# A change to a kernel

A Trainium2 kernel in Tile. Each change is traced through the code before it is run; then its result is given, and at the end why.

## The inputs

From the reference program:

~~~python
D_MODEL = 1024
BATCH = 1
SEQ = 2048
DEPTH = 1
D_MIX = D_MODEL
D_A = D_MIX // 2
D_B = D_MIX - D_A
CHUNK = 128
H_A = 4
HD_A = D_A // H_A
H_B = 4
HD_B = D_B // H_B
CONV_W = 31
D_FF = 4 * D_MODEL
IN_COLS = 2 * D_A + 2 * D_B
EPS = 1e-6
kernel_name = "hybrid_sgu_conformer_conv_block"
_drawn_inputs = setup_inputs
def setup_inputs(seed: int = 0) -> dict:
    key = jax.random.key(seed)
    ks = jax.random.split(key, 20)
    f32 = jnp.float32
    nrm = lambda k, shape, scale: jax.random.normal(k, shape, f32) * scale
    return {
        "x": jax.random.normal(ks[0], (BATCH, SEQ, D_MODEL), f32),
        "norm1_g": 1.0 + nrm(ks[1], (DEPTH, D_MODEL), 0.05),
        "w_in": nrm(ks[2], (DEPTH, D_MODEL, IN_COLS), D_MODEL ** -0.5),
        "sgu_ln_g": 1.0 + nrm(ks[3], (DEPTH, D_A), 0.05),
        "sgu_ln_b": nrm(ks[4], (DEPTH, D_A), 0.02),
        "sgu_w": nrm(ks[5], (DEPTH, H_A, CHUNK, CHUNK), CHUNK ** -0.5),
        "sgu_b": 1.0 + nrm(ks[6], (DEPTH, H_A, CHUNK), 0.1),
        "conv_w": nrm(ks[7], (DEPTH, CONV_W, D_B), CONV_W ** -0.5),
        "conv_b": nrm(ks[8], (DEPTH, D_B), 0.02),
        "conv_ln_g": 1.0 + nrm(ks[9], (DEPTH, D_B), 0.05),
        "conv_ln_b": nrm(ks[10], (DEPTH, D_B), 0.02),
        "w_out": nrm(ks[11], (DEPTH, D_MIX, D_MODEL), D_MIX ** -0.5),
        "norm2_g": 1.0 + nrm(ks[12], (DEPTH, D_MODEL), 0.05),
        "w_ff1": nrm(ks[13], (DEPTH, D_MODEL, D_FF), D_MODEL ** -0.5),
        "w_ff2": nrm(ks[14], (DEPTH, D_FF, D_MODEL), D_FF ** -0.5),
        "final_g": 1.0 + nrm(ks[15], (D_MODEL,), 0.05),
    }
def setup_inputs(seed=0):
    import zlib
    import numpy as np
    out = dict(_drawn_inputs(seed))
    spreads = {}
    factors = {'sgu_ln_g': 4.247,
     'sgu_ln_b': 24.792,
     'conv_b': 4.045,
     'conv_ln_b': 7.055,
     'conv_ln_g': 3.636,
     'sgu_b': 2.922}
    for name, (base, spread) in spreads.items():
        noise = np.random.default_rng([zlib.crc32(name.encode()), seed]).standard_normal(out[name].shape)
        drawn = base * np.exp(spread * noise) if base else spread * noise
        out[name] = __import__('jax').numpy.asarray(drawn.astype(out[name].dtype))
    for name, factor in factors.items():
        out[name] = (out[name] * factor).astype(out[name].dtype)
    return out
~~~

## The kernel

This version passes the check below.

~~~python
from contextlib import ExitStack
import concourse.bass as bass
import concourse.tile as tile
from concourse import mybir
from concourse.masks import make_identity
from concourse._compat import with_exitstack
F32 = mybir.dt.float32
F32R = mybir.dt.float32r
BF16 = mybir.dt.bfloat16
AF = mybir.ActivationFunctionType
ALU = mybir.AluOpType
P = 128
D = 1024
S = 2048
NB = 4
TB = 512
KD = D // P
NF = 32
TAPS = 31
HALO = TAPS - 1
EPS = 1e-6
V_G1, V_G2, V_LNG, V_LNB, V_CB, V_CG, V_CBE = 0, 8, 16, 20, 24, 28, 32
V_CW = 36
NV = V_CW + 4 * TAPS
@with_exitstack
def hybrid_block_kernel(
    ctx: ExitStack,
    tc: tile.TileContext,
    x: bass.AP,
    xt: bass.AP,
    w_ct: bass.AP,
    w_v: bass.AP,
    w_o: bass.AP,
    w_1: bass.AP,
    w_2: bass.AP,
    sgu_wt: bass.AP,
    sgu_b: bass.AP,
    vecs: bass.AP,
    final_g: bass.AP,
    out: bass.AP,
):
    nc = tc.nc
    const = ctx.enter_context(tc.tile_pool(name="const", bufs=1))
    main = ctx.enter_context(tc.tile_pool(name="main", bufs=31))
    t2 = ctx.enter_context(tc.tile_pool(name="t2", bufs=12))
    resid = ctx.enter_context(tc.tile_pool(name="resid", bufs=8))
    gpool = ctx.enter_context(tc.tile_pool(name="gpool", bufs=6))
    small = ctx.enter_context(tc.tile_pool(name="small", bufs=4))
    ps_mm = ctx.enter_context(tc.tile_pool(name="ps_mm", bufs=4, space=bass.MemoryType.PSUM))
    ps_cv = ctx.enter_context(tc.tile_pool(name="ps_cv", bufs=2, space=bass.MemoryType.PSUM))
    ps_tp = ctx.enter_context(tc.tile_pool(name="ps_tp", bufs=2, space=bass.MemoryType.PSUM))
    def big(name, dtype=F32):
        return main.tile([P, 1024], dtype, tag="big", name=name)
    def tmp(name, dtype=F32):
        return t2.tile([P, 512], dtype, tag="tmp", name=name)
    def mm_tile(name):
        return ps_mm.tile([P, 512], F32, tag="mm", name=name)
    def tp_tile(name):
        return ps_tp.tile([P, 512], F32, tag="tp", name=name)
    def split(src, hi, lo):
        nc.scalar.copy(hi, src)
        nc.gpsimd.tensor_tensor(lo, src, hi.bitcast(F32), op=ALU.subtract)
    def load_split(ap, name):
        raw = big(f"{name}_raw")
        nc.sync.dma_start(raw, ap)
        hi = big(f"{name}_hi", F32R)
        lo = big(f"{name}_lo", F32R)
        split(raw, hi, lo)
        return hi, lo
    def mm3(ps, terms):
        n = len(terms)
        for i, ((lh, ll), (rh, rl)) in enumerate(terms):
            nc.tensor.matmul(ps, lh, rh, start=(i == 0), stop=False)
            nc.tensor.matmul(ps, lh, rl, start=False, stop=False)
            nc.tensor.matmul(ps, ll, rh, start=False, stop=(i == n - 1))
    def pair(hl, sl):
        return hl[0][:, sl], hl[1][:, sl]
    ident = const.tile([P, P], F32, name="ident")
    make_identity(nc, ident)
    ones = const.tile([P, P], F32, name="ones")
    nc.vector.memset(ones, 1.0)
    nhalf = const.tile([P, 4], F32, name="nhalf")
    nc.vector.memset(nhalf, -0.5)
    vec = const.tile([P, NV], F32, name="vec")
    nc.sync.dma_start(vec, vecs)
    def v(off, j):
        return vec[:, off + j:off + j + 1]
    r1 = const.tile([P, 16], F32, name="r1")
    def rsqrt(dst, src, mul):
        ve = small.tile([P, 4], F32, tag="ve", name="ve")
        n = dst.shape[1]
        nc.vector.tensor_scalar(ve[:, :n], src, mul, EPS, op0=ALU.mult, op1=ALU.add)
        nc.gpsimd.tensor_tensor(dst, ve[:, :n], nhalf[:, :n], op=ALU.pow)
    def sumsq(dst, src):
        junk = t2.tile([P, 1024], BF16, tag="tmp", name="junk")
        nc.scalar.activation(junk, src, AF.Square, accum_out=dst)
    def norm1_stats(b):
        ss = small.tile([P, 4], F32, tag="ss", name="ss1")
        for i in range(4):
            xin = big("xin")
            nc.sync.dma_start(xin, x[(4 * b + i) * P:(4 * b + i + 1) * P, :])
            sumsq(ss[:, i:i + 1], xin)
        rsqrt(r1[:, 4 * b:4 * b + 4], ss, 1.0 / D)
    def make_h(b):
        ps = tp_tile("rbc")
        for i in range(4):
            dg = small.tile([P, P], F32, tag="dg", name="dg")
            nc.vector.tensor_scalar_mul(dg, ident, r1[:, 4 * b + i:4 * b + i + 1])
            nc.tensor.matmul(ps[:, i * P:(i + 1) * P], ones, dg, start=True, stop=True)
        h = []
        for kp in range(4):
            xk = big("xt")
            nc.sync.dma_start(xk, xt[b, kp].rearrange("p a t -> p (a t)"))
            hi, lo = big("h_hi", F32R), big("h_lo", F32R)
            for a in range(2):
                sl = slice(a * 512, a * 512 + 512)
                hf = tmp("hf")
                nc.vector.scalar_tensor_tensor(
                    hf, xk[:, sl], v(V_G1, 2 * kp + a), ps, op0=ALU.mult, op1=ALU.mult)
                split(hf, hi[:, sl], lo[:, sl])
                h.append((hi[:, sl], lo[:, sl]))
        return h
    def proj_cols(h, col, name):
        w = load_split(w_ct[col].rearrange("p k c -> p (k c)"), f"w{col}")
        ps = mm_tile(name)
        mm3(ps, [(pair(w, slice(k * P, k * P + P)), h[k]) for k in range(KD)])
        return ps
    prev_g = [None] * 4
    def stage_g(b, h, mix):
        for j in range(4):
            pg = proj_cols(h, 12 + j, "pg")
            sg = tmp("sg")
            nc.scalar.activation(sg, pg, AF.Sigmoid)
            pv = proj_cols(h, 8 + j, "pv")
            g = gpool.tile([P, HALO + TB], F32, tag="g", name="g")
            if b == 0:
                nc.gpsimd.memset(g[:, :HALO], 0.0)
            else:
                nc.gpsimd.tensor_copy(g[:, :HALO], prev_g[j][:, TB:])
            nc.vector.tensor_tensor(g[:, HALO:], pv, sg, op=ALU.mult)
            prev_g[j] = g
            conv(b, j, g, mix)
    def conv(b, j, g, mix):
        acc = ps_cv.tile([P, 512], F32, tag="cv", name="acc")
        c = tmp("c")
        cw = V_CW + j * TAPS
        nc.vector.tensor_scalar(
            acc, g[:, 0:TB], vec[:, cw:cw + 1], v(V_CB, j), op0=ALU.mult, op1=ALU.add)
        for k in range(1, TAPS):
            nc.vector.scalar_tensor_tensor(
                c if k == TAPS - 1 else acc, g[:, k:k + TB], vec[:, cw + k:cw + k + 1], acc,
                op0=ALU.mult, op1=ALU.add)
        pt = tp_tile("ct")
        st = small.tile([P, 4, 6], F32, tag="st", name="st")
        mv = small.tile([P, 4, 2], F32, tag="mv", name="mv")
        rs = small.tile([P, 4], F32, tag="rs", name="rs")
        ch = tmp("ch")
        for i in range(4):
            nc.tensor.transpose(pt[:, i * P:(i + 1) * P], c[:, i * P:(i + 1) * P], ident)
        for i in range(4):
            nc.vector.bn_stats(st[:, i, :], pt[:, i * P:(i + 1) * P])
            nc.vector.bn_aggr(mv[:, i, :], st[:, i, :])
        rsqrt(rs, mv[:, :, 1], 1.0)
        for i in range(4):
            nc.vector.tensor_scalar(
                ch[:, i * P:(i + 1) * P], pt[:, i * P:(i + 1) * P], mv[:, i, 0:1], rs[:, i:i + 1],
                op0=ALU.subtract, op1=ALU.mult)
        pb = tp_tile("cb")
        for i in range(4):
            nc.tensor.transpose(pb[:, i * P:(i + 1) * P], ch[:, i * P:(i + 1) * P], ident)
        y = tmp("y")
        nc.scalar.activation(y, pb, AF.Silu, scale=v(V_CG, j), bias=v(V_CBE, j))
        split(y, *mix[4 + j])
    def stage_v(b, h, mix):
        wv = []
        for kp in range(4):
            w = load_split(w_v[kp].rearrange("p a c -> p (a c)"), "wv")
            wv += [pair(w, slice(0, 512)), pair(w, slice(512, 1024))]
        vh = []
        for i in range(4):
            ps = mm_tile("pvv")
            mm3(ps, [((h[k][0][:, i * P:(i + 1) * P], h[k][1][:, i * P:(i + 1) * P]), wv[k])
                     for k in range(KD)])
            gv = tmp("gv")
            nc.scalar.activation(gv, ps, AF.Gelu)
            st = small.tile([P, 6], F32, tag="vst", name="vst")
            mv = small.tile([P, 2], F32, tag="vmv", name="vmv")
            rs = small.tile([P, 1], F32, tag="vrs", name="vrs")
            nc.vector.bn_stats(st, gv)
            nc.vector.bn_aggr(mv, st)
            rsqrt(rs, mv[:, 1:2], 1.0)
            vn = tmp("vn")
            nc.vector.tensor_scalar(
                vn, gv, mv[:, 0:1], rs, op0=ALU.subtract, op1=ALU.mult)
            vh.append(vn)
        for j in range(4):
            pu = proj_cols(h, j, "pu")
            u = tmp("u")
            nc.scalar.activation(u, pu, AF.Gelu)
            pm = tp_tile("sgu")
            for i in range(4):
                nc.tensor.matmul(
                    pm[:, i * P:(i + 1) * P], vh[i][:, j * P:(j + 1) * P], wt[:, j, :],
                    start=True, stop=True)
            pm3 = pm.rearrange("p (c t) -> p c t", t=P)
            nc.vector.scalar_tensor_tensor(
                pm3, pm3, v(V_LNG, j), cbias[:, j:j + 1, :].to_broadcast([P, 4, P]),
                op0=ALU.mult, op1=ALU.add)
            a = tmp("a")
            nc.vector.tensor_tensor(a, pm, u, op=ALU.mult)
            split(a, *mix[j])
    def mix_tiles():
        m = []
        for _ in range(4):
            hi, lo = big("m_hi", F32R), big("m_lo", F32R)
            for a in range(2):
                sl = slice(a * 512, a * 512 + 512)
                m.append((hi[:, sl], lo[:, sl]))
        return m
    def stage_o(b, mix):
        x2 = []
        for i in range(4):
            t = resid.tile([P, D], F32, tag="x2", name="x2")
            nc.sync.dma_start(t, x[(4 * b + i) * P:(4 * b + i + 1) * P, :])
            x2.append(t)
        for dh in range(2):
            wo = []
            for kp in range(4):
                w = load_split(w_o[dh, kp].rearrange("p a c -> p (a c)"), "wo")
                wo += [pair(w, slice(0, 512)), pair(w, slice(512, 1024))]
            for i in range(4):
                ps = mm_tile("po")
                mm3(ps, [((mix[k][0][:, i * P:(i + 1) * P], mix[k][1][:, i * P:(i + 1) * P]), wo[k])
                         for k in range(KD)])
                xs = x2[i][:, dh * 512:dh * 512 + 512]
                nc.vector.tensor_tensor(xs, ps, xs, op=ALU.add)
        return x2
    def stage_h(x2):
        h2 = []
        for i in range(4):
            ss = small.tile([P, 1], F32, tag="ss2", name="ss2")
            r2 = small.tile([P, 1], F32, tag="r2", name="r2")
            sumsq(ss, x2[i])
            rsqrt(r2, ss, 1.0 / D)
            t = big("h2")
            nc.scalar.activation(t, x2[i], AF.Copy, scale=r2)
            h2.append(t)
        ht = []
        for kp in range(4):
            hi, lo = big("h2_hi", F32R), big("h2_lo", F32R)
            for a in range(2):
                k = 2 * kp + a
                sl = slice(a * 512, a * 512 + 512)
                ps = tp_tile("ht")
                for i in range(4):
                    nc.tensor.transpose(
                        ps[:, i * P:(i + 1) * P], h2[i][:, k * P:(k + 1) * P], ident)
                nc.scalar.activation(hi[:, sl], ps, AF.Copy, scale=v(V_G2, k))
                nc.vector.scalar_tensor_tensor(
                    lo[:, sl], ps, v(V_G2, k), hi[:, sl].bitcast(F32),
                    op0=ALU.mult, op1=ALU.subtract)
                ht.append((hi[:, sl], lo[:, sl]))
        return ht
    CH = 2
    def load_w1(c):
        return [load_split(w_1[c * CH + f].rearrange("p k c -> p (k c)"), "w1") for f in range(CH)]
    def load_w2(c):
        return [load_split(w_2[c * CH + f], "w2") for f in range(CH)]
    def stage_f(half, x2s, hts):
        nchunk = NF // CH
        w1 = load_w1(0)
        for c in range(nchunk):
            w2 = load_w2(c)
            ft = []
            for t in range(2):
                fhi, flo = big("f_hi", F32R), big("f_lo", F32R)
                fk = []
                for f in range(CH):
                    ps = mm_tile("pf")
                    mm3(ps, [(pair(w1[f], slice(k * P, k * P + P)), hts[t][k]) for k in range(KD)])
                    r = tmp("r")
                    nc.scalar.activation(r, ps, AF.Relu)
                    fq = tmp("fq")
                    nc.vector.scalar_tensor_tensor(fq, ps, 0.0, r, op0=ALU.max, op1=ALU.mult)
                    sl = slice(f * 512, f * 512 + 512)
                    split(fq, fhi[:, sl], flo[:, sl])
                    fk.append((fhi[:, sl], flo[:, sl]))
                ft.append(fk)
            if c + 1 < nchunk:
                w1 = load_w1(c + 1)
            for t in range(2):
                for i in range(4):
                    for dh in range(2):
                        ps = mm_tile("py")
                        ds = slice(dh * 512, dh * 512 + 512)
                        mm3(ps, [(pair(ft[t][f], slice(i * P, (i + 1) * P)), pair(w2[f], ds))
                                 for f in range(CH)])
                        xs = x2s[t][i][:, ds]
                        nc.vector.tensor_tensor(xs, ps, xs, op=ALU.add)
                    if c == nchunk - 1:
                        finish(2 * half + t, i, x2s[t][i])
    def finish(b, i, x3):
        ss = small.tile([P, 1], F32, tag="ss3", name="ss3")
        r3 = small.tile([P, 1], F32, tag="r3", name="r3")
        sumsq(ss, x3)
        rsqrt(r3, ss, 1.0 / D)
        o = big("o")
        nc.vector.scalar_tensor_tensor(o, x3, r3, fg, op0=ALU.mult, op1=ALU.mult)
        nc.sync.dma_start(out[(4 * b + i) * P:(4 * b + i + 1) * P, :], o)
    norm1_stats(0)
    hs = {0: make_h(0)}
    wt = const.tile([P, 4, P], F32, name="wt")
    nc.sync.dma_start(wt, sgu_wt.rearrange("h s t -> s h t"))
    nc.gpsimd.affine_select(
        out=wt, in_=wt, pattern=[[0, 4], [1, P]], compare_op=ALU.is_ge, fill=0.0,
        base=0, channel_multiplier=-1)
    cbias = const.tile([P, 4, P], F32, name="cbias")
    nc.sync.dma_start(cbias, sgu_b.unsqueeze(0).to_broadcast([P, 4, P]))
    for j in range(4):
        ps = tp_tile("rowsum")
        nc.tensor.matmul(ps[:, :P], ones, wt[:, j, :], start=True, stop=True)
        nc.vector.scalar_tensor_tensor(
            cbias[:, j, :], ps[:, :P], v(V_LNB, j), cbias[:, j, :], op0=ALU.mult, op1=ALU.add)
    fg = const.tile([P, D], F32, name="fg")
    nc.sync.dma_start(fg, final_g.unsqueeze(0).to_broadcast([P, D]))
    for half in range(2):
        b0, b1 = 2 * half, 2 * half + 1
        if half:
            norm1_stats(b0)
            hs[b0] = make_h(b0)
        mix0 = mix_tiles()
        stage_g(b0, hs[b0], mix0)
        stage_v(b0, hs[b0], mix0)
        norm1_stats(b1)
        hs[b1] = make_h(b1)
        mix1 = mix_tiles()
        stage_g(b1, hs[b1], mix1)
        xa = stage_o(b0, mix0)
        stage_v(b1, hs[b1], mix1)
        h2a = stage_h(xa)
        xb = stage_o(b1, mix1)
        h2b = stage_h(xb)
        stage_f(half, [xa, xb], [h2a, h2b])
_INS = ["x", "xt", "w_ct", "w_v", "w_o", "w_1", "w_2", "sgu_wt", "sgu_b", "vecs", "final_g"]
def kernel(x, norm1_g, w_in, sgu_ln_g, sgu_ln_b, sgu_w, sgu_b, conv_w, conv_b,
           conv_ln_g, conv_ln_b, w_out, norm2_g, w_ff1, w_ff2, final_g):
    import numpy as np
    import concourse.bacc as bacc
    from concourse.bass_utils import run_bass_kernel_spmd
    def c(a):
        return np.ascontiguousarray(a)
    xs = np.asarray(x)[0]
    wi, wo = np.asarray(w_in)[0], np.asarray(w_out)[0]
    w1, w2 = np.asarray(w_ff1)[0], np.asarray(w_ff2)[0]
    def cols(a):
        return np.asarray(a)[0].reshape(-1, P).T
    cw = np.asarray(conv_w)[0].reshape(TAPS, 4, P).transpose(2, 1, 0).reshape(P, 4 * TAPS)
    arrays = {
        "x": c(xs),
        "xt": c(xs.reshape(NB, TB, 4, 2, P).transpose(0, 2, 4, 3, 1)),
        "w_ct": c(wi.reshape(KD, P, 16, P).transpose(2, 1, 0, 3)),
        "w_v": c(wi[:, 512:1024].reshape(4, 2, P, 512).transpose(0, 2, 1, 3)),
        "w_o": c(wo.reshape(4, 2, P, 2, 512).transpose(3, 0, 2, 1, 4)),
        "w_1": c(w1.reshape(KD, P, NF, P).transpose(2, 1, 0, 3)),
        "w_2": c(w2.reshape(NF, P, D)),
        "sgu_wt": c(np.asarray(sgu_w)[0].transpose(0, 2, 1)),
        "sgu_b": c(np.asarray(sgu_b)[0]),
        "vecs": c(np.concatenate(
            [cols(a) for a in (norm1_g, norm2_g, sgu_ln_g, sgu_ln_b, conv_b, conv_ln_g, conv_ln_b)]
            + [cw], axis=1)),
        "final_g": c(final_g),
    }
    nc = bacc.Bacc("TRN2", target_bir_lowering=False, num_devices=1)
    args, ins = [], {}
    for name in _INS:
        a = arrays[name]
        ins[f"in_{name}"] = a
        args.append(nc.dram_tensor(f"in_{name}", a.shape, mybir.dt.from_np(a.dtype), kind="ExternalInput").ap())
    o = nc.dram_tensor("out_0", (S, D), F32, kind="ExternalOutput").ap()
    with tile.TileContext(nc) as tc:
        hybrid_block_kernel(tc, *args, o)
    r = run_bass_kernel_spmd(nc, [ins], core_ids=[0])
    return r.results[0]["out_0"].reshape(1, S, D)
~~~

## The check

Each version is built for the chip and then run in the instruction-level simulator with its race detector on. The run must end, and the outputs must be finite and agree with the reference within bounds. A version can fail by a data race, a semaphore race, a deadlock, NaN or inf, wrong values, a read of memory that it has not written, or a refusal by the build. The simulator fills memory that was never written with NaN and refuses most reads of bytes that still belong to an earlier tile. Tile gives a tile its slot at its first write; tiles of one tag take their slots in the order in which the code first writes them, while other ready work may be reordered; a deadlock over slots is found when the kernel is built. The race detector takes semaphore waits and drains, with what follows from them, as order. Queue order serves between TensorE's matmuls and transposes, except in the row-tile case below; on another engine it does not order a compute instruction's write after an earlier compute instruction's read, whatever the distance. It also counts as data races, when nothing orders them, two engines on one PSUM bank and 32-partition quadrant, reads included; two matmuls from different row tiles of one tiling mode into one bank and quadrant; and two Pool instructions in which different Q7 cores both read or both write the same 16 partitions, the cores being counted from each operand's start partition. A wait on an engine's compute instruction covers its earlier compute instructions. Most reads of SBUF or PSUM bytes last written under another tensor's name are refused, padding included.

## Change 1, to the kernel above

~~~diff
--- before.py
+++ after.py
@@ -20,8 +20,19 @@
 HALO = TAPS - 1
 EPS = 1e-6
 V_G1, V_G2, V_LNG, V_LNB, V_CB, V_CG, V_CBE = 0, 8, 16, 20, 24, 28, 32
-V_CW = 36
+V_FG = 36
+V_CW = 44
 NV = V_CW + 4 * TAPS
+CH = 2
+W_SLOTS = 10
+R_SLOTS = 2
+A_SLOTS = 22
+G_SLOTS = 6
+T_SLOTS = 9
+AHEAD = 5
+BG = 7
+BG_F = 3
+CONV_LAG = 2
 @with_exitstack
 def hybrid_block_kernel(
     ctx: ExitStack,
@@ -36,167 +47,234 @@
     sgu_wt: bass.AP,
     sgu_b: bass.AP,
     vecs: bass.AP,
-    final_g: bass.AP,
     out: bass.AP,
 ):
     nc = tc.nc
     const = ctx.enter_context(tc.tile_pool(name="const", bufs=1))
-    main = ctx.enter_context(tc.tile_pool(name="main", bufs=31))
-    t2 = ctx.enter_context(tc.tile_pool(name="t2", bufs=12))
+    wpool = ctx.enter_context(tc.tile_pool(name="wpool", bufs=W_SLOTS))
+    rpool = ctx.enter_context(tc.tile_pool(name="rpool", bufs=R_SLOTS))
+    act = ctx.enter_context(tc.tile_pool(name="act", bufs=A_SLOTS))
     resid = ctx.enter_context(tc.tile_pool(name="resid", bufs=8))
-    gpool = ctx.enter_context(tc.tile_pool(name="gpool", bufs=6))
+    gpool = ctx.enter_context(tc.tile_pool(name="gpool", bufs=G_SLOTS))
+    t2 = ctx.enter_context(tc.tile_pool(name="t2", bufs=T_SLOTS))
     small = ctx.enter_context(tc.tile_pool(name="small", bufs=4))
     ps_mm = ctx.enter_context(tc.tile_pool(name="ps_mm", bufs=4, space=bass.MemoryType.PSUM))
     ps_cv = ctx.enter_context(tc.tile_pool(name="ps_cv", bufs=2, space=bass.MemoryType.PSUM))
     ps_tp = ctx.enter_context(tc.tile_pool(name="ps_tp", bufs=2, space=bass.MemoryType.PSUM))
-    def big(name, dtype=F32):
-        return main.tile([P, 1024], dtype, tag="big", name=name)
     def tmp(name, dtype=F32):
         return t2.tile([P, 512], dtype, tag="tmp", name=name)
     def mm_tile(name):
         return ps_mm.tile([P, 512], F32, tag="mm", name=name)
     def tp_tile(name):
         return ps_tp.tile([P, 512], F32, tag="tp", name=name)
+    def act_pair(name):
+        return (act.tile([P, 1024], F32R, tag="act", name=f"{name}_hi"),
+                act.tile([P, 1024], F32R, tag="act", name=f"{name}_lo"))
     def split(src, hi, lo):
         nc.scalar.copy(hi, src)
         nc.gpsimd.tensor_tensor(lo, src, hi.bitcast(F32), op=ALU.subtract)
-    def load_split(ap, name):
-        raw = big(f"{name}_raw")
-        nc.sync.dma_start(raw, ap)
-        hi = big(f"{name}_hi", F32R)
-        lo = big(f"{name}_lo", F32R)
-        split(raw, hi, lo)
-        return hi, lo
+    def halves(pair):
+        return [(pair[0][:, a * 512:a * 512 + 512], pair[1][:, a * 512:a * 512 + 512])
+                for a in range(2)]
     def mm3(ps, terms):
         n = len(terms)
         for i, ((lh, ll), (rh, rl)) in enumerate(terms):
             nc.tensor.matmul(ps, lh, rh, start=(i == 0), stop=False)
             nc.tensor.matmul(ps, lh, rl, start=False, stop=False)
             nc.tensor.matmul(ps, ll, rh, start=False, stop=(i == n - 1))
-    def pair(hl, sl):
+    def cut(hl, sl):
         return hl[0][:, sl], hl[1][:, sl]
+    def blk(hl, k):
+        return cut(hl, slice(k * P, k * P + P))
+    def col_ap(c):
+        return w_ct[c].rearrange("p k c -> p (k c)")
+    stream = []
+    order_g = [c for j in range(4) for c in (12 + j, 8 + j)]
+    def plan_g():
+        stream.extend(col_ap(c) for c in order_g)
+    def plan_v():
+        stream.extend(w_v[kp].rearrange("p a c -> p (a c)") for kp in range(4))
+        stream.extend(col_ap(j) for j in range(4))
+    def plan_o():
+        stream.extend(w_o[d].rearrange("p k c -> p (k c)") for d in range(KD))
+    def plan_f():
+        for c in range(NF // CH):
+            stream.extend(w_1[c * CH + f].rearrange("p k c -> p (k c)") for f in range(CH))
+            stream.extend(w_2[c * CH + f] for f in range(CH))
+    loaded = []
+    taken = [0]
+    def prefetch(n):
+        while len(loaded) < min(taken[0] + n, len(stream)):
+            hi = wpool.tile([P, 1024], F32R, tag="w", name="w_hi")
+            lo = wpool.tile([P, 1024], F32R, tag="w", name="w_lo")
+            raw = rpool.tile([P, 1024], F32, tag="raw", name="raw")
+            nc.sync.dma_start(raw, stream[len(loaded)])
+            split(raw, hi, lo)
+            loaded.append((hi, lo))
+    def next_w():
+        prefetch(AHEAD)
+        taken[0] += 1
+        return loaded[taken[0] - 1]
     ident = const.tile([P, P], F32, name="ident")
     make_identity(nc, ident)
     ones = const.tile([P, P], F32, name="ones")
     nc.vector.memset(ones, 1.0)
-    nhalf = const.tile([P, 4], F32, name="nhalf")
+    nhalf = const.tile([P, 1], F32, name="nhalf")
     nc.vector.memset(nhalf, -0.5)
     vec = const.tile([P, NV], F32, name="vec")
     nc.sync.dma_start(vec, vecs)
     def v(off, j):
         return vec[:, off + j:off + j + 1]
-    r1 = const.tile([P, 16], F32, name="r1")
-    def rsqrt(dst, src, mul):
+    def rsqrt(dst, src, mul, ve):
+        nc.vector.tensor_scalar(ve, src, mul, EPS, op0=ALU.mult, op1=ALU.add)
+        nc.gpsimd.tensor_tensor(dst, ve, nhalf.to_broadcast(list(dst.shape)), op=ALU.pow)
+    waiting, chains, tails = [], [], []
+    def conv_chain(j, g, done):
+        acc = ps_cv.tile([P, 512], F32, tag="cv", name="acc")
+        cw = V_CW + j * TAPS
+        nc.vector.tensor_scalar(
+            acc, g[:, 0:TB], vec[:, cw:cw + 1], v(V_CB, j), op0=ALU.mult, op1=ALU.add)
+        yield
+        c = None
+        for k in range(1, TAPS):
+            if k == TAPS - 1:
+                c = tmp("c")
+            nc.vector.scalar_tensor_tensor(
+                acc if c is None else c, g[:, k:k + TB], vec[:, cw + k:cw + k + 1], acc,
+                op0=ALU.mult, op1=ALU.add)
+            yield
+        tails.append([CONV_LAG, conv_tail(j, c, done)])
+    def conv_tail(j, c, done):
+        pt = tp_tile("ct")
+        st = small.tile([P, 4, 6], F32, tag="st", name="st")
+        mv = small.tile([P, 4, 2], F32, tag="mv", name="mv")
+        rs = small.tile([P, 4], F32, tag="rs", name="rs")
         ve = small.tile([P, 4], F32, tag="ve", name="ve")
-        n = dst.shape[1]
-        nc.vector.tensor_scalar(ve[:, :n], src, mul, EPS, op0=ALU.mult, op1=ALU.add)
-        nc.gpsimd.tensor_tensor(dst, ve[:, :n], nhalf[:, :n], op=ALU.pow)
-    def sumsq(dst, src):
-        junk = t2.tile([P, 1024], BF16, tag="tmp", name="junk")
-        nc.scalar.activation(junk, src, AF.Square, accum_out=dst)
+        ch = tmp("ch")
+        for i in range(4):
+            nc.tensor.transpose(pt[:, i * P:(i + 1) * P], c[:, i * P:(i + 1) * P], ident)
+        for i in range(4):
+            nc.vector.bn_stats(st[:, i, :], pt[:, i * P:(i + 1) * P])
+            nc.vector.bn_aggr(mv[:, i, :], st[:, i, :])
+        rsqrt(rs, mv[:, :, 1], 1.0, ve)
+        for i in range(4):
+            nc.vector.tensor_scalar(
+                ch[:, i * P:(i + 1) * P], pt[:, i * P:(i + 1) * P], mv[:, i, 0:1], rs[:, i:i + 1],
+                op0=ALU.subtract, op1=ALU.mult)
+        yield
+        pb = tp_tile("cb")
+        for i in range(4):
+            nc.tensor.transpose(pb[:, i * P:(i + 1) * P], ch[:, i * P:(i + 1) * P], ident)
+        y = gpool.tile([P, HALO + TB], F32, tag="g", name="y")
+        nc.scalar.activation(y[:, :TB], pb, AF.Silu, scale=v(V_CG, j), bias=v(V_CBE, j))
+        done(j, y[:, :TB])
+    def step(n):
+        for t in list(tails):
+            t[0] -= 1
+            if t[0] <= 0:
+                if next(t[1], 0) == 0:
+                    tails.remove(t)
+        for _ in range(n):
+            while len(chains) < 2 and waiting:
+                chains.append(waiting.pop(0))
+            if not chains:
+                return
+            ch = chains.pop(0)
+            if next(ch, 0) != 0:
+                chains.append(ch)
+    def flush():
+        while waiting or chains or tails:
+            step(BG)
     def norm1_stats(b):
         ss = small.tile([P, 4], F32, tag="ss", name="ss1")
-        for i in range(4):
-            xin = big("xin")
+        ve = small.tile([P, 4], F32, tag="ve", name="ve")
+        r1 = small.tile([P, 4], F32, tag="r1", name="r1")
+        for i in range(4):
+            xin = rpool.tile([P, 1024], F32, tag="raw", name="xin")
             nc.sync.dma_start(xin, x[(4 * b + i) * P:(4 * b + i + 1) * P, :])
-            sumsq(ss[:, i:i + 1], xin)
-        rsqrt(r1[:, 4 * b:4 * b + 4], ss, 1.0 / D)
+            junk = t2.tile([P, 1024], BF16, tag="tmp", name="junk")
+            nc.scalar.activation(junk, xin, AF.Square, accum_out=ss[:, i:i + 1])
+        rsqrt(r1, ss, 1.0 / D, ve)
+        return r1
+    def spread(r):
+        ps = tp_tile("rbc")
+        dg = tmp("dg")
+        for i in range(4):
+            nc.vector.tensor_scalar_mul(dg[:, i * P:(i + 1) * P], ident, r[:, i:i + 1])
+        nc.tensor.matmul(ps, ones, dg, start=True, stop=True)
+        return ps
     def make_h(b):
-        ps = tp_tile("rbc")
-        for i in range(4):
-            dg = small.tile([P, P], F32, tag="dg", name="dg")
-            nc.vector.tensor_scalar_mul(dg, ident, r1[:, 4 * b + i:4 * b + i + 1])
-            nc.tensor.matmul(ps[:, i * P:(i + 1) * P], ones, dg, start=True, stop=True)
+        ps = spread(norm1_stats(b))
         h = []
         for kp in range(4):
-            xk = big("xt")
-            nc.sync.dma_start(xk, xt[b, kp].rearrange("p a t -> p (a t)"))
-            hi, lo = big("h_hi", F32R), big("h_lo", F32R)
-            for a in range(2):
-                sl = slice(a * 512, a * 512 + 512)
+            for a, hl in enumerate(halves(act_pair("h"))):
                 hf = tmp("hf")
+                nc.sync.dma_start(hf, xt[b, kp, :, a, :])
                 nc.vector.scalar_tensor_tensor(
-                    hf, xk[:, sl], v(V_G1, 2 * kp + a), ps, op0=ALU.mult, op1=ALU.mult)
-                split(hf, hi[:, sl], lo[:, sl])
-                h.append((hi[:, sl], lo[:, sl]))
+                    hf, hf, v(V_G1, 2 * kp + a), ps, op0=ALU.mult, op1=ALU.mult)
+                split(hf, *hl)
+                h.append(hl)
         return h
-    def proj_cols(h, col, name):
-        w = load_split(w_ct[col].rearrange("p k c -> p (k c)"), f"w{col}")
+    def proj_cols(h, name):
+        w = next_w()
         ps = mm_tile(name)
-        mm3(ps, [(pair(w, slice(k * P, k * P + P)), h[k]) for k in range(KD)])
+        mm3(ps, [(blk(w, k), h[k]) for k in range(KD)])
         return ps
-    prev_g = [None] * 4
-    def stage_g(b, h, mix):
+    prev = [None] * 4
+    def stage_g(b, h, done):
         for j in range(4):
-            pg = proj_cols(h, 12 + j, "pg")
+            pg = proj_cols(h, "pg")
             sg = tmp("sg")
             nc.scalar.activation(sg, pg, AF.Sigmoid)
-            pv = proj_cols(h, 8 + j, "pv")
+            step(BG)
+            pv = proj_cols(h, "pv")
             g = gpool.tile([P, HALO + TB], F32, tag="g", name="g")
             if b == 0:
                 nc.gpsimd.memset(g[:, :HALO], 0.0)
             else:
-                nc.gpsimd.tensor_copy(g[:, :HALO], prev_g[j][:, TB:])
+                nc.gpsimd.tensor_copy(g[:, :HALO], prev[j])
             nc.vector.tensor_tensor(g[:, HALO:], pv, sg, op=ALU.mult)
-            prev_g[j] = g
-            conv(b, j, g, mix)
-    def conv(b, j, g, mix):
-        acc = ps_cv.tile([P, 512], F32, tag="cv", name="acc")
-        c = tmp("c")
-        cw = V_CW + j * TAPS
-        nc.vector.tensor_scalar(
-            acc, g[:, 0:TB], vec[:, cw:cw + 1], v(V_CB, j), op0=ALU.mult, op1=ALU.add)
-        for k in range(1, TAPS):
-            nc.vector.scalar_tensor_tensor(
-                c if k == TAPS - 1 else acc, g[:, k:k + TB], vec[:, cw + k:cw + k + 1], acc,
-                op0=ALU.mult, op1=ALU.add)
-        pt = tp_tile("ct")
-        st = small.tile([P, 4, 6], F32, tag="st", name="st")
-        mv = small.tile([P, 4, 2], F32, tag="mv", name="mv")
-        rs = small.tile([P, 4], F32, tag="rs", name="rs")
-        ch = tmp("ch")
-        for i in range(4):
-            nc.tensor.transpose(pt[:, i * P:(i + 1) * P], c[:, i * P:(i + 1) * P], ident)
-        for i in range(4):
-            nc.vector.bn_stats(st[:, i, :], pt[:, i * P:(i + 1) * P])
-            nc.vector.bn_aggr(mv[:, i, :], st[:, i, :])
-        rsqrt(rs, mv[:, :, 1], 1.0)
-        for i in range(4):
-            nc.vector.tensor_scalar(
-                ch[:, i * P:(i + 1) * P], pt[:, i * P:(i + 1) * P], mv[:, i, 0:1], rs[:, i:i + 1],
-                op0=ALU.subtract, op1=ALU.mult)
-        pb = tp_tile("cb")
-        for i in range(4):
-            nc.tensor.transpose(pb[:, i * P:(i + 1) * P], ch[:, i * P:(i + 1) * P], ident)
-        y = tmp("y")
-        nc.scalar.activation(y, pb, AF.Silu, scale=v(V_CG, j), bias=v(V_CBE, j))
-        split(y, *mix[4 + j])
+            if b < NB - 1:
+                prev[j] = small.tile([P, HALO], F32, tag="halo", name="halo", bufs=8)
+                nc.gpsimd.tensor_copy(prev[j], g[:, TB:])
+            waiting.append(conv_chain(j, g, done))
+            step(BG)
+    written = set()
+    def new_mix():
+        return [None] * KD
+    def mix_part(mix, first):
+        for kp in range(2):
+            mix[first + 2 * kp:first + 2 * kp + 2] = halves(act_pair("m"))
     def stage_v(b, h, mix):
-        wv = []
+        ps = [mm_tile("pvv") for _ in range(4)]
         for kp in range(4):
-            w = load_split(w_v[kp].rearrange("p a c -> p (a c)"), "wv")
-            wv += [pair(w, slice(0, 512)), pair(w, slice(512, 1024))]
+            w = halves(next_w())
+            for i in range(4):
+                for a in range(2):
+                    k = 2 * kp + a
+                    (lh, ll), (rh, rl) = cut(h[k], slice(i * P, i * P + P)), w[a]
+                    nc.tensor.matmul(ps[i], lh, rh, start=(k == 0), stop=False)
+                    nc.tensor.matmul(ps[i], lh, rl, start=False, stop=False)
+                    nc.tensor.matmul(ps[i], ll, rh, start=False, stop=(k == KD - 1))
+            step(BG)
         vh = []
         for i in range(4):
-            ps = mm_tile("pvv")
-            mm3(ps, [((h[k][0][:, i * P:(i + 1) * P], h[k][1][:, i * P:(i + 1) * P]), wv[k])
-                     for k in range(KD)])
             gv = tmp("gv")
-            nc.scalar.activation(gv, ps, AF.Gelu)
+            nc.scalar.activation(gv, ps[i], AF.Gelu)
             st = small.tile([P, 6], F32, tag="vst", name="vst")
             mv = small.tile([P, 2], F32, tag="vmv", name="vmv")
             rs = small.tile([P, 1], F32, tag="vrs", name="vrs")
+            ve = small.tile([P, 1], F32, tag="vve", name="vve")
             nc.vector.bn_stats(st, gv)
             nc.vector.bn_aggr(mv, st)
-            rsqrt(rs, mv[:, 1:2], 1.0)
+            rsqrt(rs, mv[:, 1:2], 1.0, ve)
             vn = tmp("vn")
             nc.vector.tensor_scalar(
                 vn, gv, mv[:, 0:1], rs, op0=ALU.subtract, op1=ALU.mult)
             vh.append(vn)
-        for j in range(4):
-            pu = proj_cols(h, j, "pu")
-            u = tmp("u")
-            nc.scalar.activation(u, pu, AF.Gelu)
+        mix_part(mix, 0)
+        late = []
+        def gate(j, u):
             pm = tp_tile("sgu")
             for i in range(4):
                 nc.tensor.matmul(
@@ -206,109 +284,113 @@
             nc.vector.scalar_tensor_tensor(
                 pm3, pm3, v(V_LNG, j), cbias[:, j:j + 1, :].to_broadcast([P, 4, P]),
                 op0=ALU.mult, op1=ALU.add)
-            a = tmp("a")
-            nc.vector.tensor_tensor(a, pm, u, op=ALU.mult)
-            split(a, *mix[j])
-    def mix_tiles():
-        m = []
-        for _ in range(4):
-            hi, lo = big("m_hi", F32R), big("m_lo", F32R)
-            for a in range(2):
-                sl = slice(a * 512, a * 512 + 512)
-                m.append((hi[:, sl], lo[:, sl]))
-        return m
-    def stage_o(b, mix):
-        x2 = []
-        for i in range(4):
-            t = resid.tile([P, D], F32, tag="x2", name="x2")
-            nc.sync.dma_start(t, x[(4 * b + i) * P:(4 * b + i + 1) * P, :])
-            x2.append(t)
-        for dh in range(2):
-            wo = []
-            for kp in range(4):
-                w = load_split(w_o[dh, kp].rearrange("p a c -> p (a c)"), "wo")
-                wo += [pair(w, slice(0, 512)), pair(w, slice(512, 1024))]
-            for i in range(4):
-                ps = mm_tile("po")
-                mm3(ps, [((mix[k][0][:, i * P:(i + 1) * P], mix[k][1][:, i * P:(i + 1) * P]), wo[k])
-                         for k in range(KD)])
-                xs = x2[i][:, dh * 512:dh * 512 + 512]
-                nc.vector.tensor_tensor(xs, ps, xs, op=ALU.add)
-        return x2
-    def stage_h(x2):
-        h2 = []
-        for i in range(4):
-            ss = small.tile([P, 1], F32, tag="ss2", name="ss2")
-            r2 = small.tile([P, 1], F32, tag="r2", name="r2")
-            sumsq(ss, x2[i])
-            rsqrt(r2, ss, 1.0 / D)
-            t = big("h2")
-            nc.scalar.activation(t, x2[i], AF.Copy, scale=r2)
-            h2.append(t)
+            nc.vector.tensor_tensor(u, pm, u, op=ALU.mult)
+            split(u, *mix[j])
+        for j in range(4):
+            pu = proj_cols(h, "pu")
+            u = tmp("u")
+            nc.scalar.activation(u, pu, AF.Gelu)
+            if late:
+                gate(*late.pop())
+            late.append((j, u))
+            step(BG)
+        return lambda: gate(*late.pop())
+    def put_mix(mix):
+        def done(j, y):
+            written.add((id(mix), 4 + j))
+            split(y, *mix[4 + j])
+        return done
+    def rms_begin():
+        return {"acc": None, "sq": None}
+    def rms_add(state, src):
+        sq = tmp("sq")
+        nc.scalar.activation(sq, src, AF.Square)
+        if state["acc"] is None:
+            state["acc"] = sq
+        else:
+            nc.gpsimd.tensor_tensor(state["acc"], state["acc"], sq, op=ALU.add)
+    def rms_end(state):
+        ps = tp_tile("ssum")
+        for i in range(4):
+            nc.tensor.matmul(ps[:, i:i + 1], state["acc"][:, i * P:(i + 1) * P], ones[:, 0:1],
+                             start=True, stop=True)
+        ve = small.tile([P, 4], F32, tag="ve", name="ve")
+        r = small.tile([P, 4], F32, tag="r1", name="r")
+        rsqrt(r, ps[:, 0:4], 1.0 / D, ve)
+        return spread(r)
+    def load_resid(b):
+        xr = []
+        for kp in range(4):
+            t = resid.tile([P, 1024], F32, tag="xr", name="xr")
+            nc.sync.dma_start(t, xt[b, kp].rearrange("p a t -> p (a t)"))
+            xr += [t[:, 0:512], t[:, 512:1024]]
+        return xr
+    def stage_o(b, mix, xr):
+        while any((id(mix), 4 + j) not in written for j in range(4)):
+            step(BG)
+        sums = rms_begin()
+        for d in range(KD):
+            w = next_w()
+            ps = mm_tile("po")
+            mm3(ps, [(blk(w, k), mix[k]) for k in range(KD)])
+            nc.vector.tensor_tensor(xr[d], ps, xr[d], op=ALU.add)
+            rms_add(sums, xr[d])
+            step(BG)
+        return sums
+    def stage_h(xr, sums):
+        rb = rms_end(sums)
         ht = []
         for kp in range(4):
-            hi, lo = big("h2_hi", F32R), big("h2_lo", F32R)
-            for a in range(2):
+            for a, hl in enumerate(halves(act_pair("h2"))):
                 k = 2 * kp + a
-                sl = slice(a * 512, a * 512 + 512)
-                ps = tp_tile("ht")
-                for i in range(4):
-                    nc.tensor.transpose(
-                        ps[:, i * P:(i + 1) * P], h2[i][:, k * P:(k + 1) * P], ident)
-                nc.scalar.activation(hi[:, sl], ps, AF.Copy, scale=v(V_G2, k))
+                hf = tmp("hf")
                 nc.vector.scalar_tensor_tensor(
-                    lo[:, sl], ps, v(V_G2, k), hi[:, sl].bitcast(F32),
-                    op0=ALU.mult, op1=ALU.subtract)
-                ht.append((hi[:, sl], lo[:, sl]))
+                    hf, xr[k], v(V_G2, k), rb, op0=ALU.mult, op1=ALU.mult)
+                split(hf, *hl)
+                ht.append(hl)
         return ht
-    CH = 2
-    def load_w1(c):
-        return [load_split(w_1[c * CH + f].rearrange("p k c -> p (k c)"), "w1") for f in range(CH)]
-    def load_w2(c):
-        return [load_split(w_2[c * CH + f], "w2") for f in range(CH)]
-    def stage_f(half, x2s, hts):
+    def stage_f(half, xrs, hts):
         nchunk = NF // CH
-        w1 = load_w1(0)
+        sums = [rms_begin(), rms_begin()]
         for c in range(nchunk):
-            w2 = load_w2(c)
+            w1 = [next_w() for _ in range(CH)]
             ft = []
             for t in range(2):
-                fhi, flo = big("f_hi", F32R), big("f_lo", F32R)
                 fk = []
+                pairs = [hl for _ in range(CH // 2) for hl in halves(act_pair("f"))]
                 for f in range(CH):
                     ps = mm_tile("pf")
-                    mm3(ps, [(pair(w1[f], slice(k * P, k * P + P)), hts[t][k]) for k in range(KD)])
+                    mm3(ps, [(blk(w1[f], k), hts[t][k]) for k in range(KD)])
                     r = tmp("r")
                     nc.scalar.activation(r, ps, AF.Relu)
-                    fq = tmp("fq")
-                    nc.vector.scalar_tensor_tensor(fq, ps, 0.0, r, op0=ALU.max, op1=ALU.mult)
-                    sl = slice(f * 512, f * 512 + 512)
-                    split(fq, fhi[:, sl], flo[:, sl])
-                    fk.append((fhi[:, sl], flo[:, sl]))
+                    hl = pairs[f]
+                    nc.vector.scalar_tensor_tensor(r, ps, 0.0, r, op0=ALU.max, op1=ALU.mult)
+                    split(r, *hl)
+                    fk.append(hl)
+                    step(BG_F)
                 ft.append(fk)
-            if c + 1 < nchunk:
-                w1 = load_w1(c + 1)
+            w2 = [next_w() for _ in range(CH)]
             for t in range(2):
-                for i in range(4):
-                    for dh in range(2):
-                        ps = mm_tile("py")
-                        ds = slice(dh * 512, dh * 512 + 512)
-                        mm3(ps, [(pair(ft[t][f], slice(i * P, (i + 1) * P)), pair(w2[f], ds))
-                                 for f in range(CH)])
-                        xs = x2s[t][i][:, ds]
-                        nc.vector.tensor_tensor(xs, ps, xs, op=ALU.add)
+                for d in range(KD):
+                    ps = mm_tile("py")
+                    mm3(ps, [(blk(w2[f], d), ft[t][f]) for f in range(CH)])
+                    nc.vector.tensor_tensor(xrs[t][d], ps, xrs[t][d], op=ALU.add)
                     if c == nchunk - 1:
-                        finish(2 * half + t, i, x2s[t][i])
-    def finish(b, i, x3):
-        ss = small.tile([P, 1], F32, tag="ss3", name="ss3")
-        r3 = small.tile([P, 1], F32, tag="r3", name="r3")
-        sumsq(ss, x3)
-        rsqrt(r3, ss, 1.0 / D)
-        o = big("o")
-        nc.vector.scalar_tensor_tensor(o, x3, r3, fg, op0=ALU.mult, op1=ALU.mult)
-        nc.sync.dma_start(out[(4 * b + i) * P:(4 * b + i + 1) * P, :], o)
-    norm1_stats(0)
+                        rms_add(sums[t], xrs[t][d])
+                    if d % 4 == 3:
+                        step(BG_F)
+                if c == nchunk - 1:
+                    finish(2 * half + t, xrs[t], sums[t])
+    def finish(b, xr, sums):
+        rb = rms_end(sums)
+        for k in range(KD):
+            nc.vector.scalar_tensor_tensor(
+                xr[k], xr[k], v(V_FG, k), rb, op0=ALU.mult, op1=ALU.mult)
+            nc.sync.dma_start(out[k * P:(k + 1) * P, b * TB:(b + 1) * TB], xr[k])
+    plan_g(); plan_v(); plan_g(); plan_o(); plan_v(); plan_g(); plan_o(); plan_f()
+    plan_v(); plan_g(); plan_o(); plan_v(); plan_o(); plan_f()
     hs = {0: make_h(0)}
+    prefetch(3)
     wt = const.tile([P, 4, P], F32, name="wt")
     nc.sync.dma_start(wt, sgu_wt.rearrange("h s t -> s h t"))
     nc.gpsimd.affine_select(
@@ -321,27 +403,53 @@
         nc.tensor.matmul(ps[:, :P], ones, wt[:, j, :], start=True, stop=True)
         nc.vector.scalar_tensor_tensor(
             cbias[:, j, :], ps[:, :P], v(V_LNB, j), cbias[:, j, :], op0=ALU.mult, op1=ALU.add)
-    fg = const.tile([P, D], F32, name="fg")
-    nc.sync.dma_start(fg, final_g.unsqueeze(0).to_broadcast([P, D]))
-    for half in range(2):
-        b0, b1 = 2 * half, 2 * half + 1
-        if half:
-            norm1_stats(b0)
-            hs[b0] = make_h(b0)
-        mix0 = mix_tiles()
-        stage_g(b0, hs[b0], mix0)
-        stage_v(b0, hs[b0], mix0)
-        norm1_stats(b1)
-        hs[b1] = make_h(b1)
-        mix1 = mix_tiles()
-        stage_g(b1, hs[b1], mix1)
-        xa = stage_o(b0, mix0)
-        stage_v(b1, hs[b1], mix1)
-        h2a = stage_h(xa)
-        xb = stage_o(b1, mix1)
-        h2b = stage_h(xb)
-        stage_f(half, [xa, xb], [h2a, h2b])
-_INS = ["x", "xt", "w_ct", "w_v", "w_o", "w_1", "w_2", "sgu_wt", "sgu_b", "vecs", "final_g"]
+    mix = [new_mix() for _ in range(NB)]
+    xr = [None] * NB
+    sums = [None] * NB
+    kept = {}
+    def with_part(b):
+        def done(j, y):
+            if mix[b][4] is None:
+                mix_part(mix[b], 4)
+            put_mix(mix[b])(j, y)
+        return done
+    def keep(j, y):
+        kept[j] = y
+    stage_g(0, hs[0], with_part(0))
+    hs[1] = make_h(1)
+    fin = stage_v(0, hs[0], mix[0])
+    stage_g(1, hs[1], with_part(1))
+    fin()
+    xr[0] = load_resid(0)
+    sums[0] = stage_o(0, mix[0], xr[0])
+    hs[2] = make_h(2)
+    fin = stage_v(1, hs[1], mix[1])
+    stage_g(2, hs[2], keep)
+    fin()
+    h2a = stage_h(xr[0], sums[0])
+    xr[1] = load_resid(1)
+    sums[1] = stage_o(1, mix[1], xr[1])
+    h2b = stage_h(xr[1], sums[1])
+    stage_f(0, xr[0:2], [h2a, h2b])
+    hs[2] = make_h(2)
+    fin = stage_v(2, hs[2], mix[2])
+    hs[3] = make_h(3)
+    stage_g(3, hs[3], with_part(3))
+    fin()
+    mix_part(mix[2], 4)
+    for j in range(4):
+        put_mix(mix[2])(j, kept[j])
+    xr[2] = load_resid(2)
+    sums[2] = stage_o(2, mix[2], xr[2])
+    fin = stage_v(3, hs[3], mix[3])
+    h2a = stage_h(xr[2], sums[2])
+    fin()
+    flush()
+    xr[3] = load_resid(3)
+    sums[3] = stage_o(3, mix[3], xr[3])
+    h2b = stage_h(xr[3], sums[3])
+    stage_f(1, xr[2:4], [h2a, h2b])
+_INS = ["x", "xt", "w_ct", "w_v", "w_o", "w_1", "w_2", "sgu_wt", "sgu_b", "vecs"]
 def kernel(x, norm1_g, w_in, sgu_ln_g, sgu_ln_b, sgu_w, sgu_b, conv_w, conv_b,
            conv_ln_g, conv_ln_b, w_out, norm2_g, w_ff1, w_ff2, final_g):
     import numpy as np
@@ -360,15 +468,14 @@
         "xt": c(xs.reshape(NB, TB, 4, 2, P).transpose(0, 2, 4, 3, 1)),
         "w_ct": c(wi.reshape(KD, P, 16, P).transpose(2, 1, 0, 3)),
         "w_v": c(wi[:, 512:1024].reshape(4, 2, P, 512).transpose(0, 2, 1, 3)),
-        "w_o": c(wo.reshape(4, 2, P, 2, 512).transpose(3, 0, 2, 1, 4)),
+        "w_o": c(wo.reshape(KD, P, KD, P).transpose(2, 1, 0, 3)),
         "w_1": c(w1.reshape(KD, P, NF, P).transpose(2, 1, 0, 3)),
         "w_2": c(w2.reshape(NF, P, D)),
         "sgu_wt": c(np.asarray(sgu_w)[0].transpose(0, 2, 1)),
         "sgu_b": c(np.asarray(sgu_b)[0]),
         "vecs": c(np.concatenate(
             [cols(a) for a in (norm1_g, norm2_g, sgu_ln_g, sgu_ln_b, conv_b, conv_ln_g, conv_ln_b)]
-            + [cw], axis=1)),
-        "final_g": c(final_g),
+            + [np.asarray(final_g).reshape(-1, P).T, cw], axis=1)),
     }
     nc = bacc.Bacc("TRN2", target_bir_lowering=False, num_devices=1)
     args, ins = [], {}
@@ -376,8 +483,8 @@
         a = arrays[name]
         ins[f"in_{name}"] = a
         args.append(nc.dram_tensor(f"in_{name}", a.shape, mybir.dt.from_np(a.dtype), kind="ExternalInput").ap())
-    o = nc.dram_tensor("out_0", (S, D), F32, kind="ExternalOutput").ap()
+    o = nc.dram_tensor("out_0", (D, S), F32, kind="ExternalOutput").ap()
     with tile.TileContext(nc) as tc:
         hybrid_block_kernel(tc, *args, o)
     r = run_bass_kernel_spmd(nc, [ins], core_ids=[0])
-    return r.results[0]["out_0"].reshape(1, S, D)
+    return c(r.results[0]["out_0"].T).reshape(1, S, D)
~~~

### Trace

1. The diff, hunk by hunk.
   - Constants: `V_FG = 36`, `V_CW = 44`, slot counts 10/2/22/6/9.
   - Pools: `main` becomes `wpool` (w), `rpool` (raw) and `act`; t2 shrinks to 9; gpool now also holds `y`.
   - Weights: a `stream` with `prefetch`/`next_w` replaces `load_split`.
   - `rsqrt` takes `ve` from its caller and broadcasts `nhalf`.
   - Conv becomes the generators `conv_chain`/`conv_tail`, driven by `step`.
   - `make_h` uses `spread`, one 512-wide matmul. Halos move to small tiles with bufs=8.
   - `stage_v` interleaves four PSUM groups and delays its gates.
   - `stage_o`, `stage_f` and `finish` work channel-major; the output is (D, S), transposed on the host.
   - Driver: block 2's g stage runs early and its `y` tiles are kept.

2. Does the weight order match its use? The plan is g v g o v g o f v g o v o f. The calls are g0 v0 g1 o0 v1 g2 o1 f v2 g3 o2 v3 o3 f. Inside g both use 12+j then 8+j; inside v, four `w_v` then columns 0..3; inside f, two `w_1` then two `w_2`. The orders agree.

3. Layouts. `w_o` is [d, p, k, c], so `blk(w, k)` is the lhsT for input block k and output block d, with `mix[k]` as rhs [channel, 512 tokens]. `xr[2kp+a]` holds channel kp*256+a*128+p, which is output block d. `blk(w2[f], d)` is [ff rows, 128 outputs]. In vecs, 36 columns precede final_g and 8 more precede cw, so 44 is right and NV = 168. `ones.T @ dg` gives r per token on all partitions, and `acc` blocks times `ones[:, 0:1]` give token sums. The host transposes (D, S) back.

4. SBUF space in bytes per partition, with 32-byte padding. w 40960, raw 8192, act 90112, resid 32768, g 6*2176 = 13056, tmp 18432: 203520. Const: 512+512+32+672+2048+2048 = 5824. Small: (9*32+96)*4 = 1536, halo 8*128 = 1024. The sum is 211904 against about 212,800 usable (about 208 KiB), so it fits by about 900. PSUM uses 4+2+2 = 8 banks.

5. Chain progress. A chain yields 31 times and ends on call 32; `None != 0` puts it back, and the default 0 drops it. In `stage_g(0)` there are 49 calls: 7 after j=0, then 14 per j. Chain 0 ends at call 49, chain 1 at 78, chain 2 at 113, chain 3 at 142. Each tail runs its first part two steps later and `done` one step after that. `stage_o(0)` spins until all four `(id(mix), 4+j)` are in `written`; the lists live in `mix`, so ids are unique. Block 1's chains end by call 256, inside `stage_v(1)`, and its last `done` comes in that stage's j=3 step. Thus all mix blocks are written before use.

6. Can act's 22 slots cycle? At `stage_v(0)`: h0 8, h1 8, mix0[4,5] 2, mix0[0,1] 2, mix0[2,3] 2 = 22; mix0[6,7] comes in `stage_g(1)`, after h0's last read. At `stage_v(1)`: h1 8, h2 8, mix1[4,5] 2, mix1[0,1] 2, mix1[6,7] 2 = 22, and mix1[2,3] waits for h1. Its write, `gate(2)`, follows the j=3 `proj_cols`, the last reader of h1, and that reader needs no new act tile. In `stage_f`, h2a 8 + h2b 8 + 4 leaves 2 for the next chunk. No cycle appears.

7. Do the kept `y` tiles starve gpool? Four `y` hold 4 of 6 slots as `stage_g(3)` begins. g0 and g1 take the other two; g2 waits for a release, while chain 0's final reads stand in the code after g2's and g3's writes. Chain 0 needs its PSUM acc and a tmp slot for `c`. tmp then holds four vn, one u, sg2, sg3: 7 of 9, so `c` is the eighth. pv2 and pv3 hold two of four mm slots. Chain 0 can therefore finish and free g0; it is ready work that may move ahead of the blocked write. The kept tiles are also freed by `put_mix(mix[2])`, whose splits need only act slots that are available. The suspected deadlock is broken.

8. tmp elsewhere. The `sums` accumulator stays across `stage_v(1)` and `stage_g(2)`. Near u1 in `stage_v(1)`: acc 1, vn 4, u0, u1, ch6, c7 = 9, which fits; u0 leaves through `gate(0)` and ch6 through its transposes. In `stage_g(2)`, vn 4 + u + acc = 6, plus sg and one c. `stage_h` before the last `fin()` holds 6, plus dg and hf. None waits on a later tile of its own tag.

9. Weight slots. `prefetch(5)` runs before `taken` grows, so five pairs match ten slots. In `stage_f` the second `next_w` asks for a sixth pair while `w1[0]` is unread; that pair's split merely waits, its raw holding one of two slots. The reads of `w1[0]` do not depend on it.

10. tp with 2 slots: `ssum` ends once `ve` is written, before `rbc` takes its slot. `rbc` is released after eight Vector reads, whose outputs need hf and act slots counted above. A waiting pb or sgu tile holds nothing those reads need.

11. PSUM accumulation. The interleaved `stage_v` groups have one bank each, with start only at k=0. The Trainium skill's PSUM page says a `first_mm` clears a whole bank's bits in the quadrants written; `ps[:, i:i+1]` in `rms_end` shares a bank, but each of those matmuls is a complete group and data is not cleared, so earlier columns survive.

12. Operands and written bytes. GpSimd touches only SBUF, for example in halo copies, additions of squares, splits and pow with a step-0 `nhalf`. Halo tiles: 12 written through 8 slots, each read one block later. `g[:, :HALO]` is memset or copied and `g[:, HALO:]` multiplied, so conv reads g[0:542] fully written. Only `y[:, :TB]` is read. The in-place `hf`, `r`, `u` and `xr` use identical patterns. Input and output DMAs act on named tiles, so Tile's dependencies order them.

13. Forecast: no certain fault is found. The riskiest new access is g2's slot in `stage_g(3)`, beside the kept `y`; it closes because chain 0 has a free tmp slot for `c` and does not depend on g2. The remaining risk is the tight SBUF sum and slot scheduling. A pass is expected.

Verdict before the run: it passes the check (chance of passing: 77 in 100).

### Result

The version passed the check.

## Why change 1 passed

A near version read memory that it had not written, or went out of bounds:

~~~text
RuntimeError: Attempt to read data for sbuf tensor m_hi_761 (id: 134) accessed memory that's potentially conflicting with
  - h_lo_128 (line 72, id: 23)
~~~

From that version to this one:

~~~diff
--- before.py
+++ after.py
@@ -240,4 +240,5 @@
             waiting.append(conv_chain(j, g, done))
             step(BG)
+    written = set()
     def new_mix():
         return [None] * KD
@@ -297,4 +298,5 @@
     def put_mix(mix):
         def done(j, y):
+            written.add((id(mix), 4 + j))
             split(y, *mix[4 + j])
         return done
@@ -325,4 +327,6 @@
         return xr
     def stage_o(b, mix, xr):
+        while any((id(mix), 4 + j) not in written for j in range(4)):
+            step(BG)
         sums = rms_begin()
         for d in range(KD):
~~~

The weakest place is `stage_o(0, mix[0], xr[0])`, whose first `mm3` reads all eight `mix[k]`. Each `mix[4 + j]` is written only when a conv tail reaches `done`, and `step` drives the tails.

Counting from the printed code:
- `stage_g(0)` makes 49 chain calls, the eight steps of `stage_v(0)` reach 105, and the eight of `stage_g(1)` reach 161.
- Block 0's chain 3 ends at call 142, inside the step that ends at 147.
- `CONV_LAG = 2` puts the first part of its tail in the step that ends at 161, the last of `stage_g(1)`. `done` needs one step more.

Without the loop, the d = 0 matmuls are therefore traced before the split that writes `mix[0][7]`. `while any((id(mix), 4 + j) not in written for j in range(4))` runs that one step first.

The near version lacked only `written`, its `add` and this loop. Its refused read of `m_hi_761` fits the unwritten second half of the tile that holds `mix[0][6]` and `mix[0][7]`, in a slot that an `h_lo` had held. The pair is likely, since the message names no block.

The deciding rule comes from the check and the message: a read traced before its write, in a slot that an earlier tile had held, finds that tile's bytes. Tile orders only the accesses as the code writes them.

On a chip. No chip run of this version is shown, and a pass in the simulator leaves that open.

The trace in hindsight. The forecast was right. Step 5 decided it: it counted the chains to call 142 and named the loop that "spins until all four" are in `written`. It did not carry the count on to the end of `stage_g(1)`, where exactly one `done` of block 0 is still pending, so step 13 ranked g2's slot as riskiest instead. Recounts agree: 256 for block 1, with its last `done` in the j=3 step; 211904 bytes against about 212,800; 22 act slots; 9 tmp slots. Step 7's deadlock reasoning leaned on ready work moving ahead, and the pass settles that doubt and the tight SBUF sum for this build.

To carry over. When writes are moved into generators that a step counter advances, count the steps up to the first consumer and check that a line forces every pending write to be traced before that read.
